# A change to a kernel

A Trainium2 kernel in raw Bass. Each change is traced through the code before it is run; then its result is given, and at the end why.

## The inputs

From the reference program:

~~~python
D_MODEL = 1024
BATCH = 1
SEQ = 256
DEPTH = 2
GRID_W = 64
CTX_LEN = 256
N_MIXERS = 4
EPS = 1e-6
ROPE_THETA = 10000.0
Q_BLOCK = 128
FNET_GROUPS = 8
FNET_GROUP_DIM = D_MODEL // FNET_GROUPS
DIFF_HEAD_DIM = 64
DIFF_HEADS = D_MODEL // (2 * DIFF_HEAD_DIM)
HGRN_EXPAND = 128
HGRN_HEADS = D_MODEL // HGRN_EXPAND
HGRN_HEAD_V = D_MODEL // HGRN_HEADS
HGRN_FORGET_DIM = HGRN_HEADS * HGRN_EXPAND
HGRN_CHUNK = 64
GQA_HEAD_DIM = 128
GQA_Q_HEADS = D_MODEL // GQA_HEAD_DIM
GQA_KV_HEADS = 2
GQA_GROUP = GQA_Q_HEADS // GQA_KV_HEADS
D_FF = -(-8 * D_MODEL // (3 * 256)) * 256
N_FNET_LAYERS = len(range(0, DEPTH, N_MIXERS))
N_DIFF_LAYERS = len(range(1, DEPTH, N_MIXERS))
N_HGRN_LAYERS = len(range(2, DEPTH, N_MIXERS))
N_GQA_LAYERS = len(range(3, DEPTH, N_MIXERS))
DEPTH_2 = 1
D_MIX = D_MODEL
D_LRU = D_MIX // 2
LRU_HEADS = 8
LRU_HEAD_DIM = D_LRU // LRU_HEADS
CONV_WIDTH = 4
LRU_C = 8.0
D_GLA = D_MIX - D_LRU
GLA_HEADS = 4
GLA_DV = D_GLA // GLA_HEADS
TOP_K = 2
def setup_inputs(seed=0):
    out = dict(first_inputs(seed))
    for name, value in second_inputs(seed + 1).items():
        if name != "x":
            out[name + "_2"] = value
    return out
def setup_inputs(seed=0):
    import zlib
    import numpy as np
    out = dict(_drawn_inputs(seed))
    spreads = {}
    factors = {'diff_q_gain': 3.458,
     'diff_k_gain': 4.78,
     'lru_br_2': 18.485,
     'lru_bi_2': 3.961,
     'gla_ba_2': 8.0,
     'b_coarse_2': 8.0,
     'b_fine_2': 8.0,
     'diff_subln_gain': 2.671}
    for name, (base, spread) in spreads.items():
        noise = np.random.default_rng([zlib.crc32(name.encode()), seed]).standard_normal(out[name].shape)
        drawn = base * np.exp(spread * noise) if base else spread * noise
        out[name] = __import__('jax').numpy.asarray(drawn.astype(out[name].dtype))
    for name, factor in factors.items():
        out[name] = (out[name] * factor).astype(out[name].dtype)
    return out
~~~

## The kernel

This version passes the check below. Parts that the changes do not touch are left out, as marked.

~~~python
import math
from contextlib import ExitStack
import numpy as np
import concourse.bass as bass
from concourse import mybir
F32 = mybir.dt.float32
F32R = mybir.dt.float32r
I32 = mybir.dt.int32
U32 = mybir.dt.uint32
ALU = mybir.AluOpType
ACT = mybir.ActivationFunctionType
AX = mybir.AxisListType.X
P = 128
D = 1024
KC = 8
L = 256
# ... lines 17 to 22 left out
BW = 2048
# ... lines 24 to 38 left out
NCON = 0
# ... lines 40 to 48 left out
NSM = 0
# ... lines 50 to 56 left out
class Eng:
# ... lines 58 to 62 left out
    def wait(self, *toks):
        for t in toks:
# ... lines 65 to 72 left out
            self.q.append(lambda e, t=t: e.wait_ge(t.sem, t.val))
    def op(self, fn, deps, inc=True):
        self.wait(*deps)
        if not inc:
            self.q.append(lambda e: fn(e))
            return None
        self.n += 1
        self.q.append(lambda e: fn(e).then_inc(self.sem, 1))
        return Tok(self.sem, self.n)
    def now(self):
        return Tok(self.sem, self.n) if self.n else None
# ... lines 84 to 86 left out
    def tt(self, out, a, b, op, *deps):
        return self.op(lambda e: e.tensor_tensor(out, a, b, op), deps)
    def ts(self, out, a, s1, op0, *deps):
        return self.op(lambda e: e.tensor_scalar(out, a, s1, None, op0), deps)
    def ts2(self, out, a, s1, op0, s2, op1, *deps):
        return self.op(lambda e: e.tensor_scalar(out, a, s1, s2, op0, op1), deps)
    def stt(self, out, a, s, op0, b, op1, *deps):
        return self.op(lambda e: e.scalar_tensor_tensor(out, a, s, b, op0, op1), deps)
    def cp(self, out, a, *deps):
        return self.op(lambda e: e.tensor_copy(out, a), deps)
    def memset(self, out, v, *deps):
        return self.op(lambda e: e.memset(out, v), deps)
# ... lines 99 to 102 left out
    def act(self, out, a, f, *deps, bias=0.0, scale=1.0, acc=None):
        if acc is not None:
            return self.op(lambda e: e.activation(out, a, f, bias=bias, scale=scale, accum_out=acc), deps)
        return self.op(lambda e: e.activation(out, a, f, bias=bias, scale=scale), deps)
    def mm(self, out, lhsT, rhs, start, stop, *deps, inc=False, skip=False):
        return self.op(lambda e: e.matmul(out, lhsT, rhs, start=start, stop=stop, skip_group_check=skip),
                       deps, inc)
    def tr(self, out, a, ident, *deps, inc=False):
        return self.op(lambda e: e.transpose(out, a, ident), deps, inc)
def program(nc, wblk, cols_d, cons_d, small_d, wa2_d, xin_d, dft_d, out_d):
    ctx = ExitStack()
    with ctx:
# ... lines 115 to 118 left out
        T = Eng(sem("s_pe"))
        V = Eng(sem("s_dve"))
        A = Eng(sem("s_act"))
        G = Eng(sem("s_pool"))
        S = Eng(sem("s_sp"))
# ... lines 124 to 126 left out
        cons = sb("cons", [P, NCON])
        small = sb("small", [P, NSM])
        wa2 = sb("wa2", [16, 256])
        xT = sb("xT", [P, KC, L2])
        rst = sb("rst", [P, 2, L2])
# ... lines 132 to 140 left out
        def own(name, shape, dt=F32):
            g = nc.sbuf_tensor(name, shape, dt)
            held_mem.append(g)
# ... lines 144 to 147 left out
        whi = own("whi", [P, 2, BW], F32R)
        wlo = own("wlo", [P, 2, BW], F32R)
        hT = own("hT", [P, KC, L2])
        U = own("U", [P, 4, KC, 256])
# ... lines 152 to 158 left out
        bank = [ctx.enter_context(nc.psum_tensor(f"bank{i}", [P, 512], F32)) for i in range(8)]
        free = [None] * 8
# ... lines 161 to 163 left out
        def take_bank():
            while avail[rr[0] % len(avail)] in held:
                rr[0] += 1
            i = avail[rr[0] % len(avail)]
            rr[0] += 1
            return i
        def col(name, i=0, n=1):
            a = CAT[name][0] + i
            return cols[:, a:a + n]
        def con(name):
            return cons[:, KAT[name][0]:KAT[name][1]]
        def sml(name):
            return small[:, SAT[name][0]:SAT[name][1]]
# ... lines 177 to 184 left out
        s_in = {}
        def load(name, dst, src):
            s_in[name] = Tok(sem("s_in_" + name), 16)
            A.q.append(lambda e: e.dma_start(dst, src).then_inc(s_in[name].sem, 16))
        load("cols", cols[:, :], cols_d)
        load("x", xT[:, :, :], xin_d)
        load("cons", cons[:, :], cons_d)
        load("dft", dft[:, :], dft_d)
        load("small", small[:, :], small_d)
        load("wa2", wa2[:, :], wa2_d)
        eps = lcol[:, 60:61]
        t_eps = G.memset(eps, EPS)
        ident = con("ident")
        ones = con("ones")
# ... lines 199 to 201 left out
        more = {}
        def fetch(tag, used=BW):
            n = len(tags)
            tags.append(tag)
            if more:
                i = n - more["base"]
                slot = (more["base"] + i % RING2) % RING if i % RING2 < RING else i % RING2
                before = n - RING if i < RING else n - RING2
                S.wait(released[before] if not RING <= i < RING2 else more["free"])
            else:
                slot = n % RING
                if n >= RING:
                    S.wait(released[n - RING])
            uses[slot] = uses.get(slot, 0) + 1
            place[n] = (slot, Tok(s_ring[slot], 16 * uses[slot]))
            dst, src = ring_slots[slot][:, 0:used], wblk[n, :, 0:used]
            S.q.append(lambda e: e.dma_start(dst, src).then_inc(s_ring[slot], 16))
            return n
        def landed(n, used=BW):
            T.wait(place[n][1])
            return ring_slots[place[n][0]][:, 0:used]
        def weights(tag, used=BW):
            n = fetch(tag, used)
            return n, landed(n, used)
        parts_free = [None, None]
        parts_n = [0]
        plan = [(("fnet", b), BW) for b in range(4)]
        for layer in range(2):
            plan += [(("fin", layer, b), BW) for b in range(22)]
# ... lines 231 to 237 stand in the diff
            if plan and not going:
                tag, used = plan.pop(0)
                n = fetch(tag, used)
                going.append([tag, used, n, parts_n[0] % 2, 0, []])
                parts_n[0] += 1
        def split_piece():
            if not going:
                return
            tag, used, n, j, h, toks = going[0]
            slot, tok = place[n]
            r = slice(h * used // 4, (h + 1) * used // 4)
            w, hi, lo = ring_slots[slot][:, r], whi[:, j, r], wlo[:, j, r]
            t = A.act(hi, w, ACT.Copy, tok, parts_free[j])
            toks.append((G if h == 1 else V).tt(lo, w, hi.bitcast(F32), ALU.subtract, t, tok))
            going[0][4] += 1
            if h == 3:
                going.pop()
                released[n] = toks
                ahead.append((tag, j, whi[:, j, 0:used], wlo[:, j, 0:used], toks))
        def parts(tag, pieces=4):
            if not ahead:
                split_begin()
            while not ahead:
                split_piece()
            got_tag, j, wh, wl, t = ahead.pop(0)
            assert got_tag == tag, (got_tag, tag)
# ... lines 264 to 267 left out
        def mm3(out, w, x, start, stop, *deps, inc=False, swap=False, skip=False):
            T.wait(*deps)
            for n, (i, j) in enumerate(((0, 0), (0, 1), (1, 0))):
                a, b = (x[i], w[j]) if swap else (w[i], x[j])
                t = T.mm(out, a, b, start and n == 0, stop and n == 2, inc=inc and n == 2, skip=skip)
# ... lines 273 to 275 left out
        t_z = G.memset(cact[:, :, :, :], 0.0)
        t_c0 = A.act(cact[:, 0, :, 0:2], col("cond0", 0, 16).rearrange("p (k s) -> p k s", s=2), ACT.Silu, s_in["cols"], t_z)
        t_c2 = A.act(cact[:, 1, :, 0:1], col("cond2", 0, 8).rearrange("p (k s) -> p k s", s=1), ACT.Silu, s_in["cols"], t_z)
        mod_tok = {}
        ada_rows_ok, ada_turn = [], []
        def ada_group(layer, cg):
            cond = cact[:, 1 if layer == 2 else 0, :, :]
            for kh in range(2):
                n, w = weights(("ada", layer, cg, kh))
                w = w.rearrange("p (k c) -> p k c", k=4)
                for g in range(4):
                    t = T.mm(bank[7][32 * g:32 * g + 32, :], cond[:, 4 * kh + g, :], w[:, g, :], kh == 0, kh == 1,
                             t_c0, t_c2, ada_rows_ok, inc=(g == 3))
                release(n, t)
            ada_flush()
            ta = A.act(arow[:, :], bank[7][:, :], ACT.Copy, t, T.now() if layer or cg else None)
            ada_rows_ok[:] = [ta]
            ada_turn.append((layer, cg, ta))
        def ada_flush():
            while ada_turn:
                layer, cg, ta = ada_turn.pop(0)
                b = take_bank()
                for j in range(4):
                    t = T.mm(bank[b][:, 2 * j:2 * j + 2], arow[:, j * P:(j + 1) * P], con("sel"), True, True, ta, free[b],
                             s_in["cons"], inc=(j == 3))
                pv = bank[b][:, 0:8].rearrange("p (c s) -> p s c", s=2)
                for s in range(1 if layer == 2 else 2):
                    o = s * 48 + cg * 4
                    free[b] = V.tt(mod[:, layer, o:o + 4], pv[:, s, :], col(f"ada{layer}", cg * 4, 4), ALU.add, t,
                                   s_in["cols"])
# ... lines 306 to 310 left out
        def gain_cols(layer, s, part, gname, goff):
# ... lines 312 to 314 left out
            t = V.stt(amod[:, o:o + 8], m, 1.0, ALU.add, col(gname, goff, 8), ALU.mult, mod_tok[(layer, s, part)])
# ... lines 316 to 318 left out
        def sumsq(src, n, t_src, inv, sq, sq_free):
            guard = [V.now(), T.now()]
            b = take_bank()
            for c in range(KC):
                if c % 2:
                    ts = V.tt(sq[:, c, 0:n], src[:, c, :], src[:, c, :], ALU.mult, per_chunk(t_src, c), sq_free)
                else:
                    ts = A.act(sq[:, c, 0:n], src[:, c, :], ACT.Square, per_chunk(t_src, c), sq_free)
                t = T.mm(bank[b][:, 0:n], ones, sq[:, c, 0:n], c == 0, c == KC - 1, free[b], ts, s_in["cons"],
                         inc=(c == KC - 1))
            return rsqrt_of(bank[b][:, 0:n], rst[:, 0, 0:n], inv, t, b, guard)
        def rsqrt_of(src, dst, inv, t, b, guard=None):
            t1 = A.act(dst, src, ACT.Sqrt, t, t_eps, guard, bias=eps, scale=inv)
            free[b] = t1
            return V.recip(dst, dst, t1)
        def norm(streams, n, t_src, sq, sq_free, dst, dst_free):
            tr = sumsq(xT[:, :, 0:n], n, t_src, 1.0 / D, sq, sq_free)
            done = {}
            for c in range(KC):
                done[c] = []
                for (a, b_), acols, bcol, tk in streams:
                    y = dst[:, c, a:b_] if bcol is None else sq[:, c, a:b_]
                    t = V.stt(y, xT[:, c, a:b_], acols[:, c:c + 1], ALU.mult, rst[:, 0, a:b_], ALU.mult, tr, tk,
# ... lines 342 to 350 left out
        def pair_of(hi, lo, src, *deps):
            t = A.act(hi, src, ACT.Copy, *deps)
            return V.tt(lo, src, hi.bitcast(F32), ALU.subtract, t)
        def columns(tag, nblk, rhs, n, t_rhs, sink, first=0):
            for b in range(first, first + nblk):
                j, wh, wl, tw = parts((tag, b))
                ws = [w.rearrange("p (k c) -> p k c", k=KC) for w in (wh, wl)]
                i = None
                for m in range(2):
                    if n == L2 or m == 0:
                        i = take_bank()
                    o = 0 if n == L2 else m * n
                    for k in range(KC):
                        t = mm3(bank[i][:, o:o + n], [w[:, k, m * P:(m + 1) * P] for w in ws], [x[:, k, 0:n] for x in rhs],
                                k == 0, k == KC - 1, free[i], tw, per_chunk(t_rhs, k),
                                inc=(k == KC - 1 and (m == 1 or n == L2)))
                    if n == L2:
                        free[i] = sink(2 * b + m, bank[i][:, :], t)
                    elif m == 1:
                        free[i] = sink(b, bank[i][:, 0:2 * n].rearrange("p (m n) -> p m n", m=2), t)
                parts_free[j] = t
        def rows(tag, first, nblk, lhs, ntile, t_lhs, sink):
            for b in range(first, first + nblk):
                j, wh, wl, tw = parts((tag, b))
                ws = [w.rearrange("p (k c) -> p k c", k=KC) for w in (wh, wl)]
                for pr in range(ntile // 2):
                    i = take_bank()
                    for m in range(2):
                        tile = 2 * pr + m
                        for k in range(KC):
                            t = mm3(bank[i][:, m * 256:(m + 1) * 256], [w[:, k, :] for w in ws],
                                    [x[:, k, tile * P:(tile + 1) * P] for x in lhs], k == 0, k == KC - 1, free[i], tw,
                                    per_chunk(t_lhs, k), inc=(m == 1 and k == KC - 1), swap=True)
                    free[i] = sink(b - first, pr, bank[i][:, :].rearrange("p (m n) -> p m n", m=2), t)
                parts_free[j] = t
# ... lines 386 to 447 left out
        def ffn_phase(layer, n, streams, t_src, gate_cols, each):
            t_mem = everything()
            give_back(2)
            H = (own(f"Hh{layer}", [P, KC, n], F32R), own(f"Hl{layer}", [P, KC, n], F32R))
# ... lines 452 to 454 left out
            th = norm(streams, n, t_src, squares(hid), t_mem, H, t_mem)
# ... lines 456 to 466 left out
        lat, cx, both = (0, L), (L, L2), (0, L2)
        th = norm([(lat, a0l, lambda c: modcol(0, 0, 0, c), t0l), (cx, a0c, lambda c: modcol(0, 1, 0, c), t0c)],
# ... lines 469 to 475 left out
        T.wait(s_in["dft"])
        for t4 in range(4):
            for g2 in range(4):
# ... lines 479 to 483 left out
                src = bank[i][:, :].rearrange("p (m n) -> p m n", m=2)
                dst = U[:, t4, 2 * g2:2 * g2 + 2, :]
# ... lines 486 to 523 left out
        t_ffn = everything()
        give_back(2)
        H = (own("Hh", [P, KC, L2], F32R), own("Hl", [P, KC, L2], F32R))
        att = own("att", [P, 14336])
        th = norm([(lat, a1l, lambda c: modcol(1, 0, 0, c), t1l), (cx, a1c, lambda c: modcol(1, 1, 0, c), t1c)],
                  L2, tx, part(att, 0, KC, L2), t_ffn, H, t_ffn)
        t_ffn = t_ffn + everything()
# ... lines 531 to 544 left out
        sq = part(att, 10240, 4, L2)
# ... lines 546 to 553 left out
        def head_norm(view, gname, t, n):
            j = pend_n[0] % 2
            pend_n[0] += 1
            tq = G.tt(sq[:, j, :].rearrange("p (m n) -> p m n", m=n), view, view, ALU.mult, t, sq_ok[j])
# ... lines 558 to 562 left out
            t3 = V.stt(view, view, col(gname), ALU.mult, r.rearrange("p (m n) -> p m n", m=n), ALU.mult, t2, t)
            rst_ok[j] = t3
            return t3
        def rope(view, t):
# ... lines 567 to 572 left out
            t1 = V.tt(sv, pv, sind, ALU.mult, tm, sq_ok[j])
            free[b] = t1
            t2 = G.tt(view, view, cosd, ALU.mult, tm)
            t3 = G.tt(view, view, sv, ALU.add, t1, t2)
# ... lines 577 to 632 left out
        def scores(h, qt):
# ... lines 634 to 636 left out
            for c in range(2):
                b = take_bank()
                pr = slice(64 * c, 64 * c + 64)
                tm = T.mm(bank[b][:, :], qT[pr, h, qt * P:(qt + 1) * P], kT[pr, h, :], True, True, free[b],
                          q_ok[h], k_ok[h], inc=True)
                t1 = V.red(sc_[:, c:c + 1], bank[b][:, :], ALU.max, tm, wq_ok[j])
                t1 = V.ts(sc_[:, 2 + c:3 + c], sc_[:, c:c + 1], -0.125, ALU.mult, t1)
                t2 = A.act(pbuf[:, j, c, :], bank[b][:, :], ACT.Exp, t1, pb_ok[j], bias=sc_[:, 2 + c:3 + c], scale=0.125,
                           acc=sc_[:, 4 + c:5 + c])
                free[b] = t2
                res.append(t2)
            t3 = V.recip(sc_[:, 6:8], sc_[:, 4:6], res)
            t4 = V.tt(sc_[:, 8:9], sc_[:, 7:8], nlam, ALU.mult, t3, t_nlam)
            t5 = V.ts(pbuf[:, j, 1, :], pbuf[:, j, 1, :], sc_[:, 8:9], ALU.mult, t4, res)
            t6 = V.stt(pbuf[:, j, 0, :], pbuf[:, j, 0, :], sc_[:, 6:7], ALU.mult, pbuf[:, j, 1, :], ALU.add, t5)
            wq_ok[j] = t6
            return t6
        def turn(h, qt, t6):
            j = (2 * h + qt) % 2
            b = take_bank()
            for k in range(4):
                tm = T.tr(bank[b][:, k * P:(k + 1) * P], pbuf[:, j, 0, k * P:(k + 1) * P], ident, free[b], t6, inc=(k == 3))
            pb_ok[j] = tm
            t7 = A.act(WT[:, h % 2, :, qt * P:(qt + 1) * P], bank[b][:, :].rearrange("p (k n) -> p k n", k=4), ACT.Copy,
# ... lines 661 to 663 left out
        def values(h):
            b = take_bank()
            for k in range(4):
                tm = T.mm(bank[b][:, 0:L], vt[:, k, h * P:(h + 1) * P], WT[:, h % 2, k, :], k == 0, k == 3, free[b],
                          w_tok[(h, 0)], w_tok[(h, 1)], v_ok, inc=(k == 3))
            wt_ok[h % 2] = tm
            free[b] = A.act(oT[:, h, :], bank[b][:, 0:L], ACT.Copy, tm, t_ffn)
            o_tok.append(free[b])
# ... lines 672 to 687 left out
        tq = G.tt(so.rearrange("p a (b n) -> p (a b) n", b=2), oT[:, :, :], oT[:, :, :], ALU.mult, o_tok, everything())
        t_att = everything()
        for pr in range(4):
            b = take_bank()
            tm = T.mm(bank[b][:, :], ones, so[:, pr, :], True, True, free[b], tq, inc=True)
            t2 = rsqrt_of(bank[b][:, :], rst[:, pr % 2, :], 1.0 / P, tm, b, [V.now(), G.now()])
            o2 = slice(2 * pr, 2 * pr + 2)
            t2 = V.stt(oT[:, o2, :], oT[:, o2, :], sgc, ALU.mult, rst[:, pr % 2, :].rearrange("p (m n) -> p m n", m=2),
                       ALU.mult, t2, t_sg)
            od[2 * pr] = od[2 * pr + 1] = pair_of(H[0][:, o2, 0:L], H[1][:, o2, 0:L], oT[:, o2, :], t2, t_att)
        tx = {}
        def add_sink(layer, chunk6):
            def f(b, ps, t):
                for m in range(2):
                    c = 2 * b + m
                    tx[c] = V.stt(xT[:, c, 0:L], ps[:, m, :], modcol(layer, 0, chunk6, c), ALU.mult, xT[:, c, 0:L],
                                  ALU.add, t, mod_tok[(layer, 0, chunk6)])
                return tx[c]
            return f
        columns("dout", 4, H, L, od, add_sink(1, 2))
        a1l, t1l = gain_cols(1, 0, 4, "ng", 24)
        tx = ffn_phase(1, L, [(lat, a1l, lambda c: modcol(1, 0, 3, c), t1l)], tx, lambda s, c: modcol(1, s, 5, c), lambda: None)
        a2, t2a = gain_cols(2, 0, 1, "gmix", 0)
        t_ffn = everything()
        give_back(2)
        H = (own("Hh2", [P, KC, L], F32R), own("Hl2", [P, KC, L], F32R))
        M = (own("Mh", [P, KC, L], F32R), own("Ml", [P, KC, L], F32R))
        wls = own("wls", [P, 2, KC * 16], F32R)
        mx = own("mx", [P, 14608])
        th = norm([(lat, a2, lambda c: modcol(2, 0, 0, c), t2a)], L, tx, part(mx, 0, KC, L2), t_ffn, H, t_ffn)
        t_ffn = t_ffn + everything()
        lx = part(mx, 0, 4, 260)
        ly = part(mx, 1040, 4, L)
        gq = part(mx, 2064, 2, L)
        gk = part(mx, 2576, 2, L)
        gv = part(mx, 3088, 2, 512)
        gg = part(mx, 4112, 4, L)
        xc = part(mx, 5136, 4, L)
        lr_ = part(mx, 6160, 4, L)
        li_ = part(mx, 7184, 4, L)
        la = part(mx, 0, 4, L)
        w0 = part(mx, 8208, 4, L)
        w1 = part(mx, 9232, 4, L)
        glr = part(mx, 10256, L)
        sq = part(mx, 10512, KC, L2)
        mix = tmp.rearrange("p a (b n) -> p (a b) n", b=2)
        tz = G.memset(lx[:, :, 0:3], 0.0, t_ffn)
        got = {}
        def in_sink(b, ps, t):
            if b < 2:
                r = A.act(lx[:, 2 * b:2 * b + 2, 3:3 + L], ps, ACT.Copy, t, t_ffn)
            elif b < 4:
                r = A.act(ly[:, 2 * b - 4:2 * b - 2, :], ps, ACT.Gelu_apprx_tanh, t, t_ffn)
            elif b == 4:
                r = V.ts(gq[:, :, :], ps, 0.125, ALU.mult, t, t_ffn)
            elif b == 5:
                r = V.cp(gk[:, :, :], ps, t, t_ffn)
            else:
# ... lines 746 to 759 stand in the diff
        for k in range(KC):
# ... lines 761 to 938 stand in the diff
        t_prev = everything()
        give_back()
        hT = sb("hTm", [P, KC, L])
        Sw = sb("Sw", [P, NE // 2, L])
        th = norm([(lat, a2, lambda c: modcol(2, 0, 3, c), t2a)], L, tx, squares(Sw), t_prev, hT, t_prev)
        th = [th[c] for c in range(KC)]
        wrt = sml("wrt").rearrange("p (k c) -> p k c", k=KC)
        b = take_bank()
        for t2 in range(2):
            for k in range(KC):
                tm = T.mm(bank[b][:, t2 * 64:t2 * 64 + 36], hT[:, k, t2 * P:(t2 + 1) * P], wrt[:, k, :], k == 0, k == KC - 1,
                          free[b], th, inc=(k == KC - 1))
        iota = con("iota")
        xg = sb("xg", [P, 2, KC, 512])
        h2 = [sb("h2hi", [P, 2, D], F32R), sb("h2lo", [P, 2, D], F32R)]
        Gs = sb("Gs", [P, 2, 2, 512], F32R)
        ms = sb("ms", [P, 256])
        comb = ms[:, 0:64].rearrange("p (t e) -> p t e", t=2)
        rk = ms[:, 64:128].rearrange("p (t e) -> p t e", t=2)
        rkm = ms[:, 128:192].rearrange("p (t e) -> p t e", t=2)
        asg = ms[:, 192:256].rearrange("p (t e) -> p t e", t=2)
        Gw = xT[:, 2:4, L:L2].rearrange("p j (t n) -> p j t n", t=2)
        sgb, hrow = rst[:, 0, :], rst[:, 1, :]
        hidT = xT[:, 4:8, L:L2].rearrange("p k (j n) -> p j k n", j=2)
        osb = tmp.rearrange("p (j a) n -> p j (a n)", j=2)
        ring2 = sb("ring2", [P, RING2 - RING, BW])
# ... lines 965 to 968 left out
        for t2 in range(2):
            for q in range(2):
                bb = take_bank()
                for k in range(4):
                    t_tr = T.tr(bank[bb][:, k * P:(k + 1) * P], hT[:, 4 * q + k, t2 * P:(t2 + 1) * P], ident, free[bb], th,
                                inc=(k == 3))
                hi, lo = (x[:, t2, q * 512:(q + 1) * 512] for x in h2)
                t = A.act(hi, bank[bb][:, :], ACT.Copy, t_tr, t_prev)
                t = V.tt(lo, bank[bb][:, :], hi.bitcast(F32), ALU.subtract, t)
                free[bb] = t
                h2_tok.append(t)
        comb_tok, asg_tok = [], []
        for t2 in range(2):
# ... lines 982 to 985 left out
            t = V.tt(lg, bank[b][:, t2 * 64:t2 * 64 + 36], sml("rbias"), ALU.add, tm, t_prev)
            def first_max(vals, n, m, eq, ix, oh, t):
                t = V.red(m, vals, ALU.max, t)
                t = V.ts(eq, vals, m, ALU.is_equal, t)
                t = V.tt(eq, eq, iota[:, 0:n], ALU.mult, t)
                t = V.red(ix, eq, ALU.min, t)
                return V.ts(oh, iota[:, 0:n], ix, ALU.is_equal, t)
            tc_ = first_max(y(0, 4), 4, y(36), y(40, 4), y(37), y(44, 4), t)
            t = V.ts(y(38), y(36), -1.0, ALU.mult, tc_)
            tex = A.act(y(48, 4), y(0, 4), ACT.Exp, t, bias=y(38), acc=y(52))
            tpg = V.recip(y(53), y(52), tex)
            t = V.ts(y(56, 8), y(4, 8), y(44), ALU.mult, tc_)
            for g in range(1, 4):
                t = V.stt(y(56, 8), y(4 + 8 * g, 8), y(44 + g), ALU.mult, y(56, 8), ALU.add, t)
            t = first_max(y(56, 8), 8, y(64), y(66, 8), y(65), y(74, 8), t)
            t = V.stt(y(56, 8), y(74, 8), -3.0e38, ALU.mult, y(56, 8), ALU.add, t)
            toh = t = first_max(y(56, 8), 8, y(82), y(66, 8), y(65), y(84, 8), t)
            t = V.tt(y(108, 8), y(74, 8), y(84, 8), ALU.add, toh)
            for g in range(4):
                asg_tok.append(V.ts(asg[:, t2, 8 * g:8 * g + 8], y(108, 8), y(44 + g), ALU.mult, t, t_prev))
            t = V.tt(y(92), y(82), y(64), ALU.subtract, toh)
            t = A.act(y(93), y(92), ACT.Exp, t)
            t = V.ts(y(94), y(93), 1.0, ALU.add, t)
            t = V.recip(y(95), y(94), t)
            t = V.tt(y(95), y(95), y(53), ALU.mult, t, tpg)
            t = V.tt(y(96), y(95), y(93), ALU.mult, t)
            t = V.ts(y(100, 8), y(74, 8), y(95), ALU.mult, t)
            t = V.stt(y(100, 8), y(84, 8), y(96), ALU.mult, y(100, 8), ALU.add, t)
            for g in range(4):
                comb_tok.append(V.ts(comb[:, t2, 8 * g:8 * g + 8], y(100, 8), y(44 + g), ALU.mult, t))
        free[b] = comb_tok[-1]
        b = take_bank()
        tri = con("tri")
        T.mm(bank[b][:, 0:NE], tri, asg[:, 0, :], True, True, free[b], asg_tok)
        T.mm(bank[b][:, 32:64], ones, asg[:, 0, :], True, False)
        T.mm(bank[b][:, 32:64], tri, asg[:, 1, :], False, True)
        T.mm(bank[b][:, 64:96], ones, asg[:, 0, :], True, False)
        tm = T.mm(bank[b][:, 64:96], ones, asg[:, 1, :], False, True, inc=True)
        t = V.red(lcol[:, 61:62], bank[b][:, 64:96], ALU.max, tm)
        t = V.ts(lcol[:, 62:63], lcol[:, 61:62], float(SLOTS), ALU.is_gt, t)
        t_flag = V.cp(flag[:, :], lcol[:, 62:63], t)
        pv = bank[b][:, 0:64].rearrange("p (t e) -> p t e", t=2)
        t = V.stt(rk, pv, 1.0, ALU.add, asg, ALU.mult, tm)
        t_rk = V.ts(rkm, rk, -1.0, ALU.add, t)
        free[b] = t_rk
        acc = [0, 1, 2, 3]
        free[7] = ada_rows_ok
# ... lines 1033 to 1053 left out
        def last_of(tag, out, lhsT, rhs, start, stop, skip=False):
            T.q.append(lambda e: e.matmul(out, lhsT, rhs, start=start, stop=stop,
                                          skip_group_check=skip).then_inc(s_rel, 1))
            return rel(tag)
        T, V, A = Eng(sem("s_pe_r")), Eng(sem("s_dve_r")), Eng(sem("s_act_r"))
        routed = (T, V, A)
        fr = dict((i, main_free[i]) for i in range(8))
# ... lines 1061 to 1072 left out
        def gather(q, c):
# ... lines 1074 to 1081 left out
            dst = xg[:, q % 2, c, :]
# ... lines 1083 to 1097 left out
        def gate_up(p):
            q, o = p // 4, 128 * (p % 4)
            lhs = lambda k, i: xg[:, q % 2, k, o + 64 * i:o + 64 * i + 64]
            for name, bk in (("eg", 4), ("eu", 5)):
# ... lines 1102 to 1104 left out
                if name == "eg":
                    tg = t
            gu_tok[p] = t
            t1 = fr[4] = A.act(sgb, bank[4][:, :], ACT.Silu, tg, h_tok.get(p - 1), t_prev)
# ... lines 1109 to 1127 left out
        def down(p):
            lhs = lambda k, i: hidT[:, p % 2, k, 64 * i:64 * i + 64]
            for half in range(2):
                t = side_by_side(bank[6 + half], p, "ed", half, 0, lhs, [fr[6 + half], t_tok[p]], True, True)
                dst = osb[:, p % 2, half * 512:(half + 1) * 512]
# ... lines 1133 to 1136 left out
        def scatter(p):
            for c in range(KC):
                tm = T.mm(bank[acc[c // 2]][:, (c % 2) * L:(c % 2 + 1) * L], osb[:, p % 2, c * P:(c + 1) * P], Sw[:, p, :],
                          p == 0 and c % 2 == 0, p == NP - 1, acc_free[c // 2], o_tok2[(p, c // 4)], sw_tok[p],
                          skip=True, inc=(c == KC - 1))
# ... lines 1142 to 1162 left out
        T.q.append(lambda e: e.wait_ge(routed[0].sem, routed[0].n).then_inc(s_done, 1))
        T, V, A = Eng(sem("s_pe_d")), Eng(sem("s_dve_d")), Eng(sem("s_act_d"))
# ... lines 1165 to 1172 left out
        for t2 in range(2):
# ... lines 1174 to 1176 left out
        def all_tokens(p, name):
            for kh in range(2):
                for i in range(2):
                    tag = (name, 2 * p + i, kh)
                    w = landed(blk[tag]).rearrange("p (k c) -> p k c", k=4)
                    for kk in range(4):
                        for f in range(4):
                            bk = 4 + 2 * i + f // 2
                            T.wait(fd[bk], th)
# ... lines 1186 to 1192 left out
        def dense_up(p):
# ... lines 1194 to 1201 left out
            tg = {}
# ... lines 1203 to 1236 left out
        T.q.append(lambda e: e.wait_ge(s_rel, 6 * NE).then_inc(s_done, 1))
# ... lines 1238 to 1241 left out
        T, V, A = (after(x) for x in mains)
        tails = (T, V, A)
        tm = Tok(s_done, 1)
        avail[:] = [4, 5]
        free[4] = free[5] = tm
# ... lines 1247 to 1252 left out
        S.wait([tf[c] for c in range(KC)])
        S.q.append(lambda e: e.dma_start(out_d, hT[:, :, 0:L]).then_inc(s_out, 16))
        S.q.append(lambda e: e.wait_ge(s_out, 16))
# ... lines 1256 to 1285 left out
        m, at = (dft, FAT[name]) if name in FAT else (f, KAT[name])
# ... lines 1287 to 1298 left out
    row = np.repeat(np.arange(L // 64, dtype=np.float32), 64)
# ... lines 1300 to 1379 left out
    small = np.zeros((P, NSM), np.float32)
# ... lines 1381 to 1387 left out
    for name, src in (("wr", "lru_wr_2"), ("wi", "lru_wi_2")):
# ... lines 1389 to 1393 left out
    cons, dft = constants()
# ... lines 1395 to 1398 left out
    got = r.results[0]["out_0"]
    return np.ascontiguousarray(got.transpose(2, 1, 0).reshape(1, L, D))
~~~

## The check

Each version is built for the chip and then run in the instruction-level simulator with its race detector on. The run must end, and the outputs must be finite and agree with the reference within bounds. A version can fail by a data race, a semaphore race, a deadlock, NaN or inf, wrong values, a read of memory that it has not written, or a refusal by the build. The simulator fills memory that was never written with NaN and refuses most reads of bytes that still belong to an earlier tile. The race detector takes semaphore waits and drains, with what follows from them, as order. Queue order serves between TensorE's matmuls and transposes, except in the row-tile case below; on another engine it does not order a compute instruction's write after an earlier compute instruction's read, whatever the distance. It also counts as data races, when nothing orders them, two engines on one PSUM bank and 32-partition quadrant, reads included; two matmuls from different row tiles of one tiling mode into one bank and quadrant; and two Pool instructions in which different Q7 cores both read or both write the same 16 partitions, the cores being counted from each operand's start partition. A wait on an engine's compute instruction covers its earlier compute instructions. Most reads of SBUF or PSUM bytes last written under another tensor's name are refused, padding included.

## Change 1, to the kernel above

~~~diff
--- before.py
+++ after.py
@@ -231,7 +231,7 @@
             plan += [(("fout", layer, half, kb), BW if kb < 5 else BW // 2) for half in range(2) for kb in range(6)]
             if layer == 0:
                 plan += [(("din", b), BW) for b in range(12)] + [(("dout", b), BW) for b in range(4)]
-        plan += [(("win", b), BW) for b in range(10)] + [(("wout", b), BW) for b in range(4)]
+        plan += [(("win", b), BW) for b in (0, 1, 4, 5, 6, 7, 2, 3, 8, 9)] + [(("wout", b), BW) for b in range(4)]
         ahead = []
         going = []
         def split_begin():
@@ -746,14 +746,11 @@
                 r = A.act(gg[:, 2 * b - 16:2 * b - 14, :], ps, ACT.Silu, t, t_ffn)
             got[b] = r
             return r
-        columns("win", 6, H, L, th, in_sink)
         gv_tok = []
         def gv_sink(b, pr, ps, t):
             r = V.cp(gv[:, :, b * 256:(b + 1) * 256], ps, t, t_ffn)
             gv_tok.append(r)
             return r
-        rows("win", 6, 2, H, 2, th, gv_sink)
-        columns("win", 2, H, L, th, in_sink, first=8)
         twl = pair_of(wls[:, 0, :], wls[:, 1, :], sml("wlr"), s_in["small"], t_ffn)
         wl2 = [wls[:, x, :].rearrange("p (k c) -> p k c", k=KC) for x in range(2)]
         b = take_bank()
@@ -761,178 +758,220 @@
             tm = mm3(bank[b][0:16, 0:L], [w[:, k, :] for w in wl2], [x[:, k, :] for x in H], k == 0, k == KC - 1, free[b],
                      th[k], twl, inc=(k == KC - 1))
         free[b] = tglr = V.cp(glr[0:16, :], bank[b][0:16, 0:L], tm, t_ffn)
-        zb = take_bank()
-        for m in range(2):
-            tm = T.mm(bank[zb][:, m * L:(m + 1) * L], wa2[:, m * P:(m + 1) * P], glr[0:16, :], True, True, free[zb],
-                      tglr, s_in["wa2"], inc=(m == 1))
-        def log1p(out, e, s, q, t):
+        flat = lambda v: v.rearrange("p a b -> p (a b)")
+        xs = {}
+        def log1p_first(e, s, q, t):
             t = V.ts(s, e, 2.0, ALU.add, t)
             t = V.recip(s, s, t)
             t = V.tt(s, s, e, ALU.mult, t)
-            t = V.tt(q, s, s, ALU.mult, t)
-            t = V.ts(out, q, 2.0 / 17, ALU.mult, t)
-            for d_ in (15, 13, 11, 9, 7, 5, 3):
+            return V.tt(q, s, s, ALU.mult, t)
+        def log1p_last(out, s, q, t):
+            t = V.ts(out, q, 2.0 / 13, ALU.mult, t)
+            for d_ in (11, 9, 7, 5, 3):
                 t = V.stt(out, out, 2.0 / d_, ALU.add, q, ALU.mult, t)
             return V.stt(out, out, 2.0, ALU.add, s, ALU.mult, t)
         gz, gs, gw_, gt = (sq[:, i, :] for i in range(4))
         ge = sq[:, 4, :]
-        t = None
-        for m in range(2):
-            t = V.ts(gz[:, m * L:(m + 1) * L], bank[zb][:, m * L:(m + 1) * L], col("gba", m), ALU.add, tm)
-        free[zb] = t
-        t = V.ts(gs, gz, -1.0, ALU.mult, t)
-        t = V.tt(gs, gs, gz, ALU.min, t)
-        t = A.act(ge, gs, ACT.Exp, t)
-        t = log1p(gt, ge, gs, gw_, t)
-        t = V.stt(gt, gz, 0.0, ALU.min, gt, ALU.subtract, t)
-        t = V.ts(gt, gt, 1.0 / 16, ALU.mult, t)
-        tb = []
-        for m in range(8):
-            o = gz[:, m * 64:(m + 1) * 64]
-            i_ = gt[:, m * 64:(m + 1) * 64]
-            tb.append(V.op(lambda e, o=o, i_=i_: e.tensor_tensor_scan(o, i_, i_, 0.0, ALU.add, ALU.bypass), (t,)))
         gb = gz
         bl = gb.rearrange("p (m c) -> p m c", c=64)
-        te1 = A.act(gs, gb, ACT.Exp, tb)
-        te2 = A.act(gw_, gb, ACT.Exp, tb, scale=-1.0)
         dec = lcol[:, 16:24]
-        te4 = A.act(dec, bl[:, :, 63], ACT.Exp, tb)
-        te3 = []
-        for m in range(8):
-            te3.append(A.act(ge[:, m * 64:(m + 1) * 64], gb[:, m * 64:(m + 1) * 64], ACT.Exp, tb, t,
-                             bias=gb[:, m * 64 + 63:m * 64 + 64], scale=-1.0))
-        flat = lambda v: v.rearrange("p a b -> p (a b)")
-        kd, ke = sq[:, 5, :], sq[:, 6, :]
-        tke = G.tt(ke, flat(gk), ge, ALU.mult, te3, got[5])
-        tqd = V.tt(flat(gq), flat(gq), gs, ALU.mult, te1, got[4])
-        tkd = V.tt(kd, flat(gk), gw_, ALU.mult, te2, got[5])
-        b = take_bank()
-        for m in range(2):
-            for t2 in range(2):
-                tm = T.tr(bank[b][:, (2 * m + t2) * P:(2 * m + t2 + 1) * P], ke[:, m * L + t2 * P:m * L + (t2 + 1) * P], ident,
-                          free[b], tke, inc=(m == 1 and t2 == 1))
-        ket = sq[:, 7, :]
-        free[b] = tket = A.act(ket, bank[b][:, :], ACT.Copy, tm)
+        kd, ke, ket = sq[:, 5, :], sq[:, 6, :], sq[:, 7, :]
+        def gates_z():
+            zb = take_bank()
+            for m in range(2):
+                tm = T.mm(bank[zb][:, m * L:(m + 1) * L], wa2[:, m * P:(m + 1) * P], glr[0:16, :], True, True, free[zb],
+                          tglr, s_in["wa2"], inc=(m == 1))
+            t = None
+            for m in range(2):
+                t = V.ts(gz[:, m * L:(m + 1) * L], bank[zb][:, m * L:(m + 1) * L], col("gba", m), ALU.add, tm, t_ffn)
+            free[zb] = t
+            t = V.ts(gs, gz, -1.0, ALU.mult, t)
+            t = V.tt(gs, gs, gz, ALU.min, t)
+            xs["e"] = A.act(ge, gs, ACT.Exp, t)
+        def gates_first():
+            xs["q"] = log1p_first(ge, gs, gw_, xs["e"])
+        def gates_log():
+            t = log1p_last(gt, gs, gw_, xs["q"])
+            t = V.stt(gt, gz, 0.0, ALU.min, gt, ALU.subtract, t)
+            xs["log"] = V.ts(gt, gt, 1.0 / 16, ALU.mult, t)
+        def gates_sum():
+            tb = []
+            for m in range(8):
+                o = gz[:, m * 64:(m + 1) * 64]
+                i_ = gt[:, m * 64:(m + 1) * 64]
+                tb.append(V.op(lambda e, o=o, i_=i_: e.tensor_tensor_scan(o, i_, i_, 0.0, ALU.add, ALU.bypass), (xs["log"],)))
+            xs["e3"] = []
+            for m in range(8):
+                xs["e3"].append(A.act(ge[:, m * 64:(m + 1) * 64], gb[:, m * 64:(m + 1) * 64], ACT.Exp, tb,
+                                      bias=gb[:, m * 64 + 63:m * 64 + 64], scale=-1.0))
+            xs["e1"] = A.act(gs, gb, ACT.Exp, tb)
+            xs["e2"] = A.act(gw_, gb, ACT.Exp, tb, scale=-1.0)
+            xs["e4"] = A.act(dec, bl[:, :, 63], ACT.Exp, tb)
+        def gates_qk():
+            xs["ke"] = G.tt(ke, flat(gk), ge, ALU.mult, xs["e3"], got[5])
+            xs["qd"] = V.tt(flat(gq), flat(gq), gs, ALU.mult, xs["e1"], got[4])
+            xs["kd"] = V.tt(kd, flat(gk), gw_, ALU.mult, xs["e2"], got[5])
+        def keys_turn():
+            b = take_bank()
+            for m in range(2):
+                for t2 in range(2):
+                    tm = T.tr(bank[b][:, (2 * m + t2) * P:(2 * m + t2 + 1) * P], ke[:, m * L + t2 * P:m * L + (t2 + 1) * P],
+                              ident, free[b], xs["ke"], inc=(m == 1 and t2 == 1))
+            free[b] = xs["ket"] = A.act(ket, bank[b][:, :], ACT.Copy, tm)
         def st(pr, m, n):
             return xT[pr, 2 * m + n // 2, L + (n % 2) * P:L + (n % 2 + 1) * P]
         st_tok = {}
-        for n in range(3):
-            half = slice(64 * (n % 2), 64 * (n % 2) + 64)
-            b = take_bank()
-            for m in range(2):
-                o = (2 * m + n // 2) * P
-                tm = T.mm(bank[b][:, m * 256:(m + 1) * 256], ket[half, o:o + P], gv[half, n // 2, m * 256:(m + 1) * 256],
-                          True, True, free[b], tket, gv_tok, inc=(m == 1))
-            for m in range(2):
-                for hh in range(2):
-                    pr = slice(64 * hh, 64 * hh + 64)
-                    src = bank[b][pr, m * 256 + hh * P:m * 256 + (hh + 1) * P]
-                    if n == 0:
-                        r = V.cp(st(pr, m, 0), src, tm, A.now())
-                    else:
-                        r = V.stt(st(pr, m, n), st(pr, m, n - 1), dec[pr, m * 4 + n:m * 4 + n + 1], ALU.mult, src,
-                                  ALU.add, tm, te4, st_tok[(n - 1, m, hh)])
-                    st_tok[(n, m, hh)] = r
-            free[b] = r
+        def states():
+            for n in range(3):
+                half = slice(64 * (n % 2), 64 * (n % 2) + 64)
+                b = take_bank()
+                for m in range(2):
+                    o = (2 * m + n // 2) * P
+                    tm = T.mm(bank[b][:, m * 256:(m + 1) * 256], ket[half, o:o + P], gv[half, n // 2, m * 256:(m + 1) * 256],
+                              True, True, free[b], xs["ket"], gv_tok, inc=(m == 1))
+                for m in range(2):
+                    for hh in range(2):
+                        pr = slice(64 * hh, 64 * hh + 64)
+                        src = bank[b][pr, m * 256 + hh * P:m * 256 + (hh + 1) * P]
+                        if n == 0:
+                            r = V.cp(st(pr, m, 0), src, tm, t_ffn)
+                        else:
+                            r = V.stt(st(pr, m, n), st(pr, m, n - 1), dec[pr, m * 4 + n:m * 4 + n + 1], ALU.mult, src,
+                                      ALU.add, tm, xs["e4"], st_tok[(n - 1, m, hh)])
+                        st_tok[(n, m, hh)] = r
+                free[b] = r
         sTb = [rst[:, 0, :], rst[:, 1, :]]
-        tm0 = G.memset(rst[:, :, :], 0.0, V.now(), T.now())
+        tm0 = G.memset(rst[:, :, :], 0.0, t_ffn, *[th[k] for k in range(KC)])
         causal = con("causal").bitcast(U32)
         oh_tok = []
         sc_tok = {}
-        for t2 in range(2):
-            for m in range(2):
-                for hh in range(2):
-                    h = 2 * m + hh
-                    pr = slice(64 * hh, 64 * hh + 64)
+        def chunk_scores():
+            for t2 in range(2):
+                for m in range(2):
                     b = take_bank()
-                    o = m * L + t2 * P
-                    tm = T.mm(bank[b][:, 0:P], kd[pr, o:o + P], flat(gq)[pr, o:o + P], True, True, free[b], tkd, tqd,
-                              inc=True)
-                    dst = sTb[t2][:, h * P:(h + 1) * P]
-                    src = bank[b][:, 0:P]
-                    free[b] = sc_tok[(h, t2)] = V.op(
-                        lambda e, dst=dst, src=src: e.copy_predicated(dst, causal, src), (tm, tm0, s_in["cons"]))
-        for h in range(4):
-            m, hh = h // 2, h % 2
-            pr = slice(64 * hh, 64 * hh + 64)
+                    for hh in range(2):
+                        pr = slice(64 * hh, 64 * hh + 64)
+                        o = m * L + t2 * P
+                        tm = T.mm(bank[b][:, hh * P:(hh + 1) * P], kd[pr, o:o + P], flat(gq)[pr, o:o + P], True, True, free[b],
+                                  xs["kd"], xs["qd"], inc=(hh == 1))
+                    for hh in range(2):
+                        h = 2 * m + hh
+                        dst, src = sTb[t2][:, h * P:(h + 1) * P], bank[b][:, hh * P:(hh + 1) * P]
+                        free[b] = sc_tok[(h, t2)] = V.op(
+                            lambda e, dst=dst, src=src: e.copy_predicated(dst, causal, src), (tm, tm0, s_in["cons"]))
+        gm, g_sq = [], {}
+        def heads(m):
+            for hh in range(2):
+                h = 2 * m + hh
+                pr = slice(64 * hh, 64 * hh + 64)
+                b = take_bank()
+                for t2 in range(2):
+                    T.mm(bank[b][:, t2 * P:(t2 + 1) * P], gv[:, t2, h * P:(h + 1) * P], sTb[t2][:, h * P:(h + 1) * P],
+                         t2 == 0, False, free[b], sc_tok[(h, t2)], skip=True)
+                for n in range(1, 4):
+                    tm = T.mm(bank[b][:, n * 64:(n + 1) * 64], st(pr, m, n - 1),
+                              flat(gq)[pr, m * L + n * 64:m * L + (n + 1) * 64], False, n == 3, st_tok[(n - 1, m, hh)],
+                              skip=True, inc=(n == 3))
+                free[b] = r = A.act(mix[:, 4 + h, :], bank[b][:, 0:L], ACT.Copy, tm, t_ffn)
+                oh_tok.append(r)
+            v2 = mix[:, 4 + 2 * m:6 + 2 * m, :]
+            g_sq[m] = G.tt(sq[:, 1 + m, :].rearrange("p (a b) -> p a b", a=2), v2, v2, ALU.mult, oh_tok, xs["qd"], xs["kd"])
+        def heads_norm(pr):
+            v2 = mix[:, 4 + 2 * pr:6 + 2 * pr, :]
             b = take_bank()
-            for t2 in range(2):
-                T.mm(bank[b][:, t2 * P:(t2 + 1) * P], gv[:, t2, h * P:(h + 1) * P], sTb[t2][:, h * P:(h + 1) * P],
-                     t2 == 0, False, free[b], sc_tok[(h, t2)], skip=True)
-            for n in range(1, 4):
-                tm = T.mm(bank[b][:, n * 64:(n + 1) * 64], st(pr, m, n - 1), flat(gq)[pr, m * L + n * 64:m * L + (n + 1) * 64],
-                          False, n == 3, st_tok[(n - 1, m, hh)], skip=True, inc=(n == 3))
-            free[b] = r = A.act(mix[:, 4 + h, :], bank[b][:, 0:L], ACT.Copy, tm, t_ffn)
-            oh_tok.append(r)
-        gm = []
-        for pr in range(2):
-            v2 = mix[:, 4 + 2 * pr:6 + 2 * pr, :]
-            s2 = w0[:, 2 * pr:2 * pr + 2, :]
-            tq = G.tt(s2, v2, v2, ALU.mult, oh_tok, t_ffn)
-            b = take_bank()
-            tm = T.mm(bank[b][:, :], ones, flat(s2), True, True, free[b], tq, inc=True)
-            r2 = w1[:, 2 * pr:2 * pr + 2, :]
-            t2_ = rsqrt_of(bank[b][:, :], flat(r2), 1.0 / P, tm, b, t_ffn)
-            t3 = V.stt(v2, v2, col("gn"), ALU.mult, r2, ALU.mult, t2_)
-            t3 = G.tt(v2, v2, gg[:, 2 * pr:2 * pr + 2, :], ALU.mult, t3, got[8 + pr])
+            tm = T.mm(bank[b][:, :], ones, sq[:, 1 + pr, :], True, True, free[b], g_sq[pr], inc=True)
+            r2 = sq[:, 3 + pr, :]
+            t2_ = rsqrt_of(bank[b][:, :], r2, 1.0 / P, tm, b, xs["ke"])
+            t3 = V.stt(v2, v2, col("gn"), ALU.mult, r2.rearrange("p (a b) -> p a b", a=2), ALU.mult, t2_)
+            t3 = V.tt(v2, v2, gg[:, 2 * pr:2 * pr + 2, :], ALU.mult, t3, got[8 + pr])
             o2 = slice(4 + 2 * pr, 6 + 2 * pr)
             gm.append(pair_of(M[0][:, o2, :], M[1][:, o2, :], v2, t3, t_ffn))
-        tcv = []
-        for c in range(4):
-            t = V.ts2(xc[:, c, :], lx[:, c, 0:L], col("cw", c), ALU.mult, col("cb", c), ALU.add, got[c // 2], tz)
-            for k in range(1, 4):
-                t = V.stt(xc[:, c, :], lx[:, c, k:k + L], col("cw", 4 * k + c), ALU.mult, xc[:, c, :], ALU.add, t)
-            tcv.append(t)
+        tcv = {}
+        def conv(i):
+            for c in (2 * i, 2 * i + 1):
+                t = V.ts2(xc[:, c, :], lx[:, c, 0:L], col("cw", c), ALU.mult, col("cb", c), ALU.add, got[i], tz)
+                for k in range(1, 4):
+                    t = V.stt(xc[:, c, :], lx[:, c, k:k + L], col("cw", 4 * k + c), ALU.mult, xc[:, c, :], ALU.add, t)
+                tcv[c] = t
         sp, se, s_, q_, o_ = (lcol[:, 24 + 4 * i:28 + 4 * i] for i in range(5))
-        lamc = col("lam", 0, 4)
-        t = V.ts(sp, lamc, -1.0, ALU.mult)
-        t2_ = V.tt(se, sp, lamc, ALU.min, t)
-        t = A.act(se, se, ACT.Exp, t2_)
-        t = log1p(o_, se, s_, q_, t)
-        t = V.stt(o_, sp, 0.0, ALU.max, o_, ALU.add, t)
-        tsp = V.ts(o_, o_, -8.0, ALU.mult, t)
-        for wname, bname, dst in (("wr", "br", lr_), ("wi", "bi", li_)):
-            wv = sml(wname).rearrange("p (c n) -> p c n", c=4)
-            for c2 in range(2):
-                b = take_bank()
-                for m in range(2):
-                    c = 2 * c2 + m
-                    tm = T.mm(bank[b][:, m * L:(m + 1) * L], wv[:, c, :], xc[:, c, :], True, True, free[b], tcv[c],
-                              s_in["small"], inc=(m == 1))
-                for m in range(2):
-                    c = 2 * c2 + m
-                    r = A.act(dst[:, c, :], bank[b][:, m * L:(m + 1) * L], ACT.Sigmoid, tm, bias=col(bname, c))
-                free[b] = r
-        tg = A.now()
-        t = None
-        for c in range(4):
-            t = V.ts(la[:, c, :], lr_[:, c, :], o_[:, c:c + 1], ALU.mult, tg, tsp, tcv)
-        fl = [flat(v) for v in (la, w0, w1, lr_, li_, xc)]
-        fla, fw0, fw1, flr, fli, fxc = fl
-        gm_all = gm + [V.now(), G.now()]
-        tgx = G.tt(fli, fli, fxc, ALU.mult, tg)
-        te = A.act(fw1, fla, ACT.Exp, t, gm_all, T.now())
-        t = V.ts(fw0, fla, -0.5, ALU.max, t, gm_all)
-        t = V.ts(flr, fw0, 1.0 / 39916800, ALU.mult, t)
-        f = 39916800
-        for d_ in range(11, 1, -1):
-            f //= d_
-            t = V.stt(flr, flr, 1.0 / f, ALU.add, fw0, ALU.mult, t)
-        t = V.ts(fw1, fw1, -1.0, ALU.add, te)
-        tmk = V.ts(fw0, fla, -0.5, ALU.is_lt, V.now())
-        mk, fr, fw = fw0.bitcast(U32), flr, fw1
-        t = V.op(lambda e, fr=fr, mk=mk, fw=fw: e.copy_predicated(fr, mk, fw), (t, tmk))
-        t1 = V.stt(fw1, flr, 2.0, ALU.add, flr, ALU.mult, t)
-        t1 = V.ts2(fw1, fw1, -1.0, ALU.mult, 1e-30, ALU.max, t1)
-        t1 = A.act(fw1, fw1, ACT.Sqrt, t1)
-        t1 = V.tt(fw1, fw1, fli, ALU.mult, t1, tgx)
-        t = V.ts(flr, flr, 1.0, ALU.add, t1)
-        mx_tok = {4: gm[0], 5: gm[0], 6: gm[1], 7: gm[1]}
-        for c in range(4):
-            a_, u_, o2 = lr_[:, c, :], w1[:, c, :], la[:, c, :]
-            r = V.op(lambda e, a_=a_, u_=u_, o2=o2: e.tensor_tensor_scan(o2, a_, u_, 0.0, ALU.mult, ALU.add), (t,))
-            r = G.tt(mix[:, c, :], la[:, c, :], ly[:, c, :], ALU.mult, r, got[2], got[3])
-            mx_tok[c] = pair_of(M[0][:, c, :], M[1][:, c, :], mix[:, c, :], r, t_ffn)
+        def decay_rate():
+            lamc = col("lam", 0, 4)
+            t = V.ts(sp, lamc, -1.0, ALU.mult)
+            t2_ = V.tt(se, sp, lamc, ALU.min, t)
+            t = A.act(se, se, ACT.Exp, t2_)
+            t = log1p_last(o_, s_, q_, log1p_first(se, s_, q_, t))
+            t = V.stt(o_, sp, 0.0, ALU.max, o_, ALU.add, t)
+            xs["sp"] = V.ts(o_, o_, -8.0, ALU.mult, t)
+        def lru_gates():
+            for wname, bname, dst in (("wr", "br", lr_), ("wi", "bi", li_)):
+                wv = sml(wname).rearrange("p (c n) -> p c n", c=4)
+                for c2 in range(2):
+                    b = take_bank()
+                    for m in range(2):
+                        c = 2 * c2 + m
+                        tm = T.mm(bank[b][:, m * L:(m + 1) * L], wv[:, c, :], xc[:, c, :], True, True, free[b], tcv[c],
+                                  s_in["small"], inc=(m == 1))
+                    for m in range(2):
+                        c = 2 * c2 + m
+                        r = A.act(dst[:, c, :], bank[b][:, m * L:(m + 1) * L], ACT.Sigmoid, tm, t_ffn, bias=col(bname, c))
+                    free[b] = r
+                xs[wname] = r
+        fla, fw0, fw1, flr, fli, fxc = (flat(v) for v in (la, w0, w1, lr_, li_, xc))
+        def lru_decay():
+            for c in range(4):
+                t = V.ts(la[:, c, :], lr_[:, c, :], o_[:, c:c + 1], ALU.mult, xs["wr"], xs["sp"], tcv[3], tcv[2], tcv[1], tcv[0])
+            xs["th"] = A.act(fw0, fla, ACT.Tanh, t, t_ffn, scale=-1.0)
+            xs["a2"] = A.act(fw1, fla, ACT.Exp, t, t_ffn, scale=2.0)
+            xs["a"] = A.act(flr, fla, ACT.Exp, t)
+            xs["gx"] = G.tt(fli, fli, fxc, ALU.mult, xs["wi"], tcv[3])
+        def lru_input():
+            t = V.stt(fw1, fw1, 1.0, ALU.add, fw0, ALU.mult, xs["th"], xs["a2"])
+            t = V.ts(fw1, fw1, 1e-30, ALU.max, t)
+            t = A.act(fw1, fw1, ACT.Sqrt, t)
+            xs["u"] = V.tt(fw1, fw1, fli, ALU.mult, t, xs["gx"])
+        mx_tok = {}
+        def lru_scan():
+            for c in range(4):
+                a_, u_, o2 = lr_[:, c, :], w1[:, c, :], la[:, c, :]
+                r = V.op(lambda e, a_=a_, u_=u_, o2=o2: e.tensor_tensor_scan(o2, a_, u_, 0.0, ALU.mult, ALU.add),
+                         (xs["u"], xs["a"]))
+                xs[("y", c)] = G.tt(mix[:, c, :], la[:, c, :], ly[:, c, :], ALU.mult, r, got[2], got[3], t_ffn)
+        def lru_out():
+            for c in range(4):
+                mx_tok[c] = pair_of(M[0][:, c, :], M[1][:, c, :], mix[:, c, :], xs[("y", c)], t_ffn)
+        def project(b):
+            columns("win", 1, H, L, th, in_sink, first=b)
+        decay_rate()
+        project(0)
+        gates_z()
+        project(1)
+        gates_first()
+        conv(0)
+        project(4)
+        gates_log()
+        project(5)
+        gates_sum()
+        conv(1)
+        rows("win", 6, 1, H, 2, th, gv_sink)
+        gates_qk()
+        lru_gates()
+        rows("win", 7, 1, H, 2, th, lambda b, pr, ps, t: gv_sink(1, pr, ps, t))
+        keys_turn()
+        lru_decay()
+        project(2)
+        states()
+        lru_input()
+        project(3)
+        chunk_scores()
+        lru_scan()
+        project(8)
+        heads(0)
+        heads(1)
+        lru_out()
+        project(9)
+        for pr in range(2):
+            heads_norm(pr)
+        mx_tok.update({4: gm[0], 5: gm[0], 6: gm[1], 7: gm[1]})
         tx = {}
         columns("wout", 4, M, L, mx_tok, add_sink(2, 2))
         a2, t2a = gain_cols(2, 0, 4, "gffn", 0)
~~~

### Trace

1. The hunks.
- Hunk 1 reorders the `win` blocks in `plan` to 0,1,4,5,6,7,2,3,8,9. It touches the weight ring and `whi`/`wlo`.
- Hunk 2 removes the three bulk `columns`/`rows` calls.
- Hunk 3a splits the gate code into functions, shortens the log1p series from 2/17 to 2/13 and reorders the Exp calls. It touches `sq[:, 0..7]` and `dec`.
- Hunk 3b moves `tm0` earlier with new waits. `states` swaps `A.now()` for `t_ffn`.
- Hunk 3c: `chunk_scores` takes one bank per (t2, m), with both hh writing into it.
- Hunk 3d: `heads` and `heads_norm` use `sq[:, 1..4]` in place of `w0` and `w1`.
- Hunk 3e rewrites the LRU arithmetic with Tanh and Exp, and adds waits.
- Hunk 3f is the new interleaved call order.

2. Plan order. The calls ask for blocks 0, 1, 4, 5, then `rows` 6 and 7, then 2, 3, 8, 9. This matches `plan`, so `assert got_tag == tag` holds. `rows("win", 6, 1, ...)` passes b - first = 0. The second call's lambda forces 1, so `gv` columns 0:256 and 256:512 are both written. The host's ordering of `wblk` is left out and cannot be checked against the new tag order.

3. Python availability of keys. `conv(0)` follows project(0) and project(1). `conv(1)` needs `got[1]`, which is set. `gates_qk` needs `got[4]` and `got[5]`, both set earlier. `lru_scan` follows project(2) and project(3). `heads_norm` follows project(8) and project(9). Every `xs` key is set before use.

4. `decay_rate` now runs first. `V.ts(sp, lamc, ...)` has no deps. Earlier VectorE instructions waited on `s_in["cols"]` in `ada_flush`, and the chain inside is fully linked by `t`. The earlier users of lcol are partly left out. Among the printed VectorE lines, `V.cp(glr..., tm, t_ffn)` comes just before and waits on `t_ffn`, which covers earlier phases.

5. Gate buffers. `gz` is written after `tm, t_ffn`. `sq` sits at 10512..14608 of `mx`, outside the norm squares at 0..4096.
- `log1p_first` writes `gs` after `xs["e"]`, the Exp that read `gs`.
- `gates_sum` scans overwrite `gz` after `xs["log"]`, which follows the `stt` that read `gz`.
- `e3` writes `ge`, last read by VectorE in `log1p_first`. Its wait on `tb` covers the earlier VectorE instructions.
- `e1` and `e2` write `gs` and `gw_` under the same wait.
No write in this group lacks a wait on the previous reader.

6. Series accuracy. With e ≤ 1, s = e/(2+e) ≤ 1/3. The first dropped term is 2·(1/3)^15/15 ≈ 9e-9, which is negligible. In the LRU, (1+a²)·tanh(−la) equals 1−a², since tanh(−la) = (1−a²)/(1+a²) with a = exp(la). The old value was −(f+2)f with f = a−1, which is also 1−a². `flr` now holds exp(la) = a, as before.

7. `tm0`. The memset of `rst` waits on `t_ffn`, which was extended with `everything()` after `norm`, and on all `th[k]`. Between it and `copy_predicated`, no printed line uses `rst`: `heads_norm` writes its root into `sq[:, 3+pr]`. The `copy_predicated` waits on `tm0`, and `sTb` is therefore written before its first read.

8. LRU aliasing. `la` (0..1024) overlays `lx` (0..1040).
- Its write waits on all four `tcv`, the last readers of `lx`.
- `xs["a"]` overwrites `flr` after `t`, the last of the VectorE reads of `lr_`.
- `xs["wr"]` is the last sigmoid of that group and covers the earlier ones.
- `gx` waits on `xs["wi"]` and `tcv[3]`.
- The scan rewrites `la` after `xs["a"]`, the last ScalarE reader, issued after `th` and `a2`.
- `w0` and `w1` are now used only here, and are written before they are read.

9. `states`. n = 0 uses partitions 0:64 for both m, n = 1 uses 64:128, n = 2 uses 0:64. Each n takes its own bank with a single row tile, and `free[b]` guards reuse. The `xT` context half written by `V.cp` is guarded by `t_ffn`. `gv_tok` holds both copies by this point.

10. `chunk_scores`, first trip, t2 = 0, m = 0. One `take_bank()` gives b.
- hh = 0: `kd[0:64, 0:128]` against `gq[0:64, 0:128]` into `bank[b][:, 0:128]`, with `inc=False`.
- hh = 1: `kd[64:128, 0:128]` against `gq[64:128, 0:128]` into `bank[b][:, 128:256]`, with `inc=True`.
The Trainium skill's page "TensorE: Matmul & The Clock Gate" states that a matmul's row tile comes from the start partition of its operands. These two K = 64 matmuls are therefore row tiles 0 and 64 of the same tiling mode. Both outputs span all 128 partitions, so they share all four quadrants of bank b.

11. Does anything order the two? The hh = 1 matmul's deps are `free[b]`, `xs["kd"]` and `xs["qd"]`. The last two are VectorE tokens, and `free[b]` is the bank's previous reader. All three were produced before the hh = 0 matmul issued. The hh = 0 matmul increments nothing, so no token for it exists to wait on, and no drain lies between the two. The Trainium skill's page "PSUM — Partial Sum Buffer" says that different row tiles may not access one bank at the same time without software synchronization, and that such writes collide on one bank and quadrant. The check excludes queue order for exactly this case. The old loop took a fresh bank per hh, which kept the row tiles apart. The conflict repeats on all four (t2, m) trips, including the last, with o = 384.

12. Values in that bank apart from the conflict. Both matmuls have start set. The second clears bits only and nothing accumulates, so the data layout is right. The defect is the bank conflict itself.

13. `heads`. Each head keeps its own bank, with full-K matmuls followed by one row tile, as in the removed loop.
- `g_sq[0]` writes `sq[:, 1]` (`gs`) after `xs["qd"]`. `g_sq[1]` writes `sq[:, 2]` (`gw_`) after `xs["kd"]`.
- `mix[:, 4+h]` is read after `oh_tok`.

14. `heads_norm`. pr = 0 writes `sq[:, 3]` (`gt`), last read by the VectorE scans. ScalarE already waited on `tb` in `gates_sum`. pr = 1 writes `sq[:, 4]` (`ge`) under the guard `xs["ke"]`, the Pool reader. The in-place writes to `v2` follow `g_sq` through `tm` and `t2_`. Both reuses are ordered.

15. Weighing. The reorderings in steps 4, 5, 7, 8, 9, 13 and 14 each close on a printed wait, and the arithmetic is equivalent. The one unseen dependency, the host block order in step 2, could only give wrong values at the final comparison. The shared bank in `chunk_scores` is a conflict on every schedule and is met during the run, at t2 = 0, m = 0. The forecast is a PSUM data race between the two row-tile matmuls.

Verdict before the run: it fails with a data race (chance of passing: 4 in 100).

### Result

The version failed with a data race.

~~~text
PsumBankConflict: PSUM bank conflict (core 0): PE WRITE(bank6) and the earlier PE WRITE(bank6) both use PSUM bank 6, partitions 0-31, and nothing orders them: the earlier instruction is PE instruction #5469 and engine PE is only synchronized with PE instructions through #5366. PSUM collision: two Tensor Engine matmuls from different row tiles (stationary operands at SBUF partitions 0 and 64, tiling mode 64x128) write the same PSUM bank quadrant (partitions 0-127 and 0-127) without ordering. The PE array runs different row tiles of one tiling mode concurrently; on trn2 this is NRT error 1004 (PSUM_COLLISION) at 4 or more fp32 columns per matmul and silently wrong sums at 1-2 columns.
Prior Instruction I-12788 :  PE Matmult out=[dt.float32@bank6_set:[[512, 128], [1, 128]]] in=[dt.float32@mx_set+2064:[[14608, 64], [1, 128]], dt.float32@mx_set+13072:[[14608, 64], [1, 128]]] start_tensor_calc=True stop_tensor_calc=True tile_size=(64, 128) tile_position=(0, 0) 
Current Instruction I-12789 :  PE Matmult out=[dt.float32@bank6_set+128:[[512, 128], [1, 128]]] in=[dt.float32@mx_set+936976:[[14608, 64], [1, 128]], dt.float32@mx_set+947984:[[14608, 64], [1, 128]]] start_tensor_calc=True stop_tensor_calc=True tile_size=(64, 128) tile_position=(64, 0)  update:S[s_pe]++1
~~~

## Trying a fix

Steps 10 and 11 already found this fault. In `chunk_scores`, I-12788 at `tile_position=(0, 0)` is hh = 0 and I-12789 at `(64, 0)` is hh = 1; both write bank6. A repair can give each bank one row tile: pair the two m of one hh.

~~~diff
--- before.py
+++ after.py
@@ -848,14 +848,14 @@
         def chunk_scores():
             for t2 in range(2):
-                for m in range(2):
+                for hh in range(2):
                     b = take_bank()
-                    for hh in range(2):
-                        pr = slice(64 * hh, 64 * hh + 64)
+                    pr = slice(64 * hh, 64 * hh + 64)
+                    for m in range(2):
                         o = m * L + t2 * P
-                        tm = T.mm(bank[b][:, hh * P:(hh + 1) * P], kd[pr, o:o + P], flat(gq)[pr, o:o + P], True, True, free[b],
-                                  xs["kd"], xs["qd"], inc=(hh == 1))
-                    for hh in range(2):
+                        tm = T.mm(bank[b][:, m * P:(m + 1) * P], kd[pr, o:o + P], flat(gq)[pr, o:o + P], True, True, free[b],
+                                  xs["kd"], xs["qd"], inc=(m == 1))
+                    for m in range(2):
                         h = 2 * m + hh
-                        dst, src = sTb[t2][:, h * P:(h + 1) * P], bank[b][:, hh * P:(hh + 1) * P]
+                        dst, src = sTb[t2][:, h * P:(h + 1) * P], bank[b][:, m * P:(m + 1) * P]
                         free[b] = sc_tok[(h, t2)] = V.op(
                             lambda e, dst=dst, src=src: e.copy_predicated(dst, causal, src), (tm, tm0, s_in["cons"]))
~~~

Both matmuls into a bank now use one row tile, where queue order serves, and the other tile gets another bank. The bank count stays at four, each with two disjoint 128-column blocks. The second start clears only written-bits, and nothing accumulates there. `h = 2 * m + hh` still sends each block to its place in `sTb`. What remains is a fault the collision hid, later in `heads`, `heads_norm` or the LRU part; their printed waits look complete. Chance of passing: 87 in 100.

The patched version passed the check.

The run confirms that pairing the two `m` of one `hh` leaves no conflict in `chunk_scores`, and that nothing further fails behind it in this check; the patched version was not run on a chip. The patch cures the fault without an added wait. It keeps four banks of two blocks each, and the rest of the change. No other printed place needs the same mend.

## Why change 1 failed

The deciding rule is stated in the message and in the Trainium skill's page "PSUM — Partial Sum Buffer": different row tiles of one tiling mode must not write one bank and quadrant without synchronization, even at disjoint columns. Before the change, a `take_bank()` inside the `hh` loop protected these lines. A chip would be harmed too: the page and the message agree on the error for matmuls as wide as these, 128 columns each.

The trace in hindsight. Steps 10 and 11 decided it, with the trip, the row tiles and the missing token. Step 14 holds as written: `sq[:, 3]` was `gt`, whose last reads are ordered through `tb`, and `sq[:, 4]` was `ge`, guarded by `xs["ke"]`. The values o = 384 and 2·(1/3)^15/15 ≈ 9e-9 both recount.

Steps 2 and 4 rested on left-out lines. The patched version keeps the same `plan` and `decay_rate` and passed, which settles both doubts for the simulator's check.

To carry over. When a change packs several matmuls into one PSUM bank, compare the start partitions of their operands. If they are different row tiles of one tiling mode writing the same quadrants, each row tile needs its own bank, or a wait or an explicit drain between them, even with disjoint columns.
